# A change to a kernel

A Trainium2 kernel in Tile. Each change is traced through the code before it is run; then its result is given, and at the end why.

## The inputs

From the reference program:

~~~python
D_MODEL = 1024
BATCH = 1
SEQ = 1024
DEPTH = 1
GRID_W = 64
NA_WIDTH = D_MODEL // 2
NA_HEADS = 8
NA_HEAD_DIM = NA_WIDTH // NA_HEADS
WIN_ROWS_MAX = 8
WIN_COLS = 16
POOL_WIDTH = D_MODEL - NA_WIDTH
POOL_WINDOWS = (2, 4, 8, 16)
POOL_GROUPS = len(POOL_WINDOWS)
POOL_GROUP_DIM = POOL_WIDTH // POOL_GROUPS
MIX_WIDTH = NA_WIDTH + POOL_WIDTH
IN_WIDTH = 3 * NA_WIDTH + POOL_WIDTH
D_FF = -(-8 * D_MODEL // (3 * 256)) * 256
EPS = 1e-6
kernel_name = "hybrid_neighbourhood_attn_multiscale_pool_block"
_drawn_inputs = setup_inputs
def setup_inputs(seed: int = 0) -> dict:
    key = jax.random.key(seed)
    ks = jax.random.split(key, 14)
    f32 = jnp.float32
    nrm = lambda k, shape, fan_in: jax.random.normal(k, shape, f32) * fan_in ** -0.5
    gain = lambda k, shape: 1.0 + 0.02 * jax.random.normal(k, shape, f32)
    return {
        "x": jax.random.normal(ks[0], (BATCH, SEQ, D_MODEL), f32),
        "norm1_g": gain(ks[1], (DEPTH, D_MODEL)),
        "w_in": nrm(ks[2], (DEPTH, D_MODEL, IN_WIDTH), D_MODEL),
        "q_norm_g": gain(ks[3], (DEPTH, NA_HEAD_DIM)),
        "k_norm_g": gain(ks[4], (DEPTH, NA_HEAD_DIM)),
        "rpb": 0.1 * jax.random.normal(ks[5], (DEPTH, NA_HEADS, 2 * WIN_ROWS_MAX - 1, 2 * WIN_COLS - 1), f32),
        "w_pool": nrm(ks[6], (DEPTH, POOL_GROUPS, POOL_GROUP_DIM, POOL_GROUP_DIM), POOL_GROUP_DIM),
        "pool_scale": gain(ks[7], (DEPTH, POOL_WIDTH)),
        "w_out": nrm(ks[8], (DEPTH, MIX_WIDTH, D_MODEL), MIX_WIDTH),
        "norm2_g": gain(ks[9], (DEPTH, D_MODEL)),
        "w_gate": nrm(ks[10], (DEPTH, D_MODEL, D_FF), D_MODEL),
        "w_up": nrm(ks[11], (DEPTH, D_MODEL, D_FF), D_MODEL),
        "w_down": nrm(ks[12], (DEPTH, D_FF, D_MODEL), D_FF),
    }
def setup_inputs(seed=0):
    import zlib
    import numpy as np
    out = dict(_drawn_inputs(seed))
    spreads = {}
    factors = {'norm1_g': 4.401,
     'q_norm_g': 8.0,
     'k_norm_g': 8.0,
     'rpb': 17.868,
     'pool_scale': 4.978,
     'norm2_g': 12.57}
    for name, (base, spread) in spreads.items():
        noise = np.random.default_rng([zlib.crc32(name.encode()), seed]).standard_normal(out[name].shape)
        drawn = base * np.exp(spread * noise) if base else spread * noise
        out[name] = __import__('jax').numpy.asarray(drawn.astype(out[name].dtype))
    for name, factor in factors.items():
        out[name] = (out[name] * factor).astype(out[name].dtype)
    return out
~~~

## The kernel

This version passes the check below. Parts that the changes do not touch are left out, as marked.

~~~python
from contextlib import ExitStack
import concourse.bass as bass
import concourse.tile as tile
from concourse import mybir
from concourse._compat import with_exitstack
from concourse.masks import make_identity
F32 = mybir.dt.float32
F32R = mybir.dt.float32r
AF = mybir.ActivationFunctionType
ALU = mybir.AluOpType
AX = mybir.AxisListType
PSUM = bass.MemoryType.PSUM
P = 128
DM = 1024
T = 1024
KC = DM // P
NT = T // P
NPAIR = 4
HD = 64
DFF = 2816
NFC = DFF // P
EPS = 1e-6
NEG = -1.0e30
BIG = 3.0e38
CG0 = [0, 1, 3, 4]
COLPAT = [0, 1, 1, 2]
QR = [[0, 1], [0, 1, 2], [1, 2, 3], [2, 3]]
RQ = [[0, 1], [0, 1, 2], [1, 2, 3], [2, 3]]
BCOL = [0, 256, 256, 640]
BW = 896
LAG = 2
KE = 2
W0 = 42
KSS = 6
WARM = 17
CYC = [3, 3, 3, 4, 4, 4, 4, 4, 4, 4, 4, 5, 5, 5, 4, 4]
R0 = 22
FIRST = [3, 3, 4, 4, 4, 4, 4, 4, 4, 4, 4]
CYC3 = CYC
WCYC = [1] + [2] * 10 + [3]
POOL_W = [2, 4, 8, 16]
DGROUPS = [3, 4, 4]
NPF = NFC // 2
EARLY = 4
RING = 8
SLOTS = 45
@with_exitstack
def hybrid_block(ctx, tc, xT, xt, w1, wu, rpbx, wpool, wout, wgu, wd, g2, sm, out):
    nc = tc.nc
    cp = ctx.enter_context(tc.tile_pool(name="cp", bufs=1))
    sp = ctx.enter_context(tc.tile_pool(name="sp", bufs=SLOTS))
    tq = ctx.enter_context(tc.tile_pool(name="tq", bufs=3))
    mmp = ctx.enter_context(tc.tile_pool(name="mmp", bufs=4, space=PSUM))
    ssp = ctx.enter_context(tc.tile_pool(name="ssp", bufs=1, space=PSUM))
    ptp = ctx.enter_context(tc.tile_pool(name="ptp", bufs=2, space=PSUM))
    pop = ctx.enter_context(tc.tile_pool(name="pop", bufs=1, space=PSUM))
    def slot(dt, name, shape=None):
        return sp.tile(shape or [P, 1024], dt, tag="t4", name=name)
    def touch(a):
        nc.gpsimd.memset(a.bitcast(F32)[:, 0:1], 0.0)
    def bank(pool, name):
        return pool.tile([P, 512], F32, tag="b", name=name)
    sm_sb = cp.tile([P, 14], F32, name="sm_sb")
    g1_sb, psc_sb, gqk = sm_sb[:, 0:8], sm_sb[:, 8:12], sm_sb[:, 12:14]
    qscale = cp.tile([P, 1], F32, name="qscale")
    ident = cp.tile([P, P], F32, name="ident")
    make_identity(nc, ident)
    vx = cp.tile([P, NT], F32, name="vx")
    evx = cp.tile([P, NT], F32, name="evx")
    rstd = cp.tile([P, NT], F32, name="rstd")
    pin = pin_act = pin_dve = False
    def mm(*a, **k):
        i = nc.tensor.matmul(*a, **k)
        if pin:
            tc.keep_in_program_order(i)
    def tr(*a):
        i = nc.tensor.transpose(*a)
        if pin:
            tc.keep_in_program_order(i)
    def rsqrt(pool, y, v, n, nm):
        a = pool.tile([P, n], F32, name=f"rsq_{nm}", tag=f"rsq{n}")
        keep(nc.scalar.activation(a, v, AF.Ln))
        keep(nc.scalar.activation(y, a, AF.Exp, scale=-0.5))
        keepd(nc.vector.tensor_tensor(out=a, in0=y, in1=y, op=ALU.mult))
        keepd(nc.vector.scalar_tensor_tensor(out=a, in0=a, scalar=-0.5, in1=v, op0=ALU.mult, op1=ALU.mult))
        keepd(nc.vector.scalar_tensor_tensor(out=y, in0=a, scalar=1.5, in1=y, op0=ALU.add, op1=ALU.mult))
    def keep(i):
        if pin_act:
            tc.keep_in_program_order(i)
    def keepd(i):
        if pin_dve:
            tc.keep_in_program_order(i)
    def split(h, l, src):
        keep(nc.scalar.copy(h, src))
        keepd(nc.vector.tensor_tensor(out=l, in0=src, in1=h.bitcast(F32), op=ALU.subtract))
    raws = {}
    def fetch(key, src, shape, mk=None):
        name = "raw_" + "_".join(str(i) for i in key)
        raws[key] = mk(name) if mk else slot(F32, name, shape)
        nc.sync.dma_start(out=raws[key], in_=src)
    def cook(key, h, l):
        split(h, l, raws.pop(key))
    def mm3(ps, lh, ll, rh, rl, start, stop):
        mm(ps, lh, rh, start=start, stop=False)
        mm(ps, lh, rl, start=False, stop=False)
        mm(ps, ll, rh, start=False, stop=stop)
    xh, xl = [], []
    wp_h, wp_l = {}, {}
    def fetch_w1(p, kk):
        fetch(("w1", p, kk), w1[p, :, 2 * kk : 2 * kk + 2, :], [P, 2, 384])
    def fetch_first():
        w = slot(F32, "raw_w1_0_0", [P, 2, 384])
        x = slot(F32, "raw_x_0")
        raws["w1", 0, 0], raws["x", 0] = w, x
        nc.sync.dma_start(out=x[:, :512], in_=xT[0][:, :512])
        nc.sync.dma_start(out=w[:, 0], in_=w1[0, :, 0, :])
        nc.scalar.dma_start(out=sm_sb, in_=sm)
        nc.sync.dma_start(out=x[:, 512:], in_=xT[0][:, 512:])
        nc.sync.dma_start(out=w[:, 1], in_=w1[0, :, 1, :])
# ... lines 120 to 133 left out
    def cook_w1(p, kk):
        for _ in cook_w1_(p, kk):
            pass
    acc = None
    def cook_x_(k):
        nonlocal acc
# ... lines 140 to 143 left out
        for c in range(0, T, n):
            cs = slice(c, c + n)
            keep(nc.scalar.activation(h[:, cs], raw[:, cs], AF.Copy, scale=g1_sb[:, k : k + 1]))
            nc.vector.scalar_tensor_tensor(
# ... lines 148 to 151 left out
                op0=ALU.mult,
                op1=ALU.subtract,
            )
            yield
        sq = slot(F32, f"xsq_{k}")
        nc.scalar.activation(sq, raw, AF.Square)
        if k:
            m = 512 if k == KC - 1 else 0
            nc.gpsimd.tensor_tensor(out=acc[:, m:], in0=acc[:, m:], in1=sq[:, m:], op=ALU.add)
            if m:
                nc.vector.tensor_tensor(out=acc[:, :m], in0=acc[:, :m], in1=sq[:, :m], op=ALU.add)
# ... lines 163 to 166 left out
    def cook_x(k):
        for _ in cook_x_(k):
            pass
    kT, qT, vn, vs = {}, {}, {}, {}
    def proj_mm(p, t, ps, k):
        mm3(
            ps[:, :384],
            xh[k][:, t * P : t * P + P],
            xl[k][:, t * P : t * P + P],
            wp_h[p, k],
            wp_l[p, k],
            k == 0,
            k == KC - 1,
        )
    def proj_pass(p, t, ps, k, i):
        ts_ = slice(t * P, t * P + P)
        mm(
            ps[:, :384],
            (xl if i == 2 else xh)[k][:, ts_],
            (wp_l if i == 1 else wp_h)[p, k],
            start=k == 0 and i == 0,
            stop=k == KC - 1 and i == 2,
        )
    def proj_alloc(p):
        qf = slot(F32, f"qf_{p}")
        kh = slot(F32R, f"kh_{p}")
        kl = slot(F32R, f"kl_{p}")
        vnh = slot(F32R, f"vnh_{p}", [P, NT, P])
        vnl = slot(F32R, f"vnl_{p}", [P, NT, P])
        kT[p], qT[p], vn[p] = (kh, kl), qf, (vnh, vnl)
        for a in (qf, kh, kl, vnh[:, 0], vnl[:, 0]):
            touch(a)
    qks = {}
    y8s = {}
    def proj_stats(p, tt, pss, mid=None):
        v8 = tq.tile([P, 8], F32, name=f"v8_{p}_{tt}", tag="v8")
        y8 = tq.tile([P, 8], F32, name=f"y8_{p}_{tt}", tag="y8")
        y8s[p, tt] = y8
        for i, ps in enumerate(pss):
            t = 2 * tt + i
            sq = tq.tile([P, 256], F32, name=f"sq_{p}_{t}", tag="sq", bufs=2)
            keep(nc.scalar.activation(sq, ps[:, :256], AF.Square))
            s4 = tq.tile([P, 4], F32, name=f"s4_{p}_{t}", tag="s4")
            keepd(
                nc.vector.tensor_reduce(
                    out=s4, in_=sq.rearrange("p (h d) -> p h d", d=HD), axis=AX.X, op=ALU.add
                )
            )
            keepd(
                nc.vector.tensor_scalar(
                    out=v8[:, 4 * i : 4 * i + 4],
                    in0=s4,
                    scalar1=1.0 / HD,
                    scalar2=evx[:, t : t + 1],
# ... lines 221 to 223 left out
            )
        if mid:
            mid(p, tt, pss)
        rsqrt(tq, y8, v8, 8, f"q{p}_{tt}")
    def proj_norm(p, tt, pss):
        y8 = y8s.pop((p, tt))
        qk = []
        for i, ps in enumerate(pss):
            qn = tq.tile([P, 256], F32, name=f"qn_{p}_{2 * tt + i}", tag="qn", bufs=4)
# ... lines 233 to 242 left out
    def proj_vals(p, tt, pss):
        vnh, vnl = vn[p]
        for i, ps in enumerate(pss):
            t = 2 * tt + i
            keep(nc.scalar.activation(vnh[:, t, :], ps[:, 256:384], AF.Copy, scale=rstd[:, t : t + 1]))
            keepd(
                nc.vector.scalar_tensor_tensor(
# ... lines 250 to 253 left out
                    op0=ALU.mult,
                    op1=ALU.subtract,
                )
            )
    def proj_evac_a(p, tt, pss):
        proj_stats(p, tt, pss)
        proj_norm(p, tt, pss)
        proj_vals(p, tt, pss)
    def proj_evac_b(p, tt, pool=ptp):
        (kh, kl), qf = kT[p], qT[p]
        qk = qks.pop((p, tt))
        pt = bank(pool, f"qkt_{p}_{tt}")
        for s in range(2):
            for i in range(2):
                tr(
                    pt[:, s * 256 + i * P : s * 256 + i * P + P], qk[i][:, s * P : s * P + P], ident
                )
        c = slice(tt * 256, tt * 256 + 256)
        keep(nc.scalar.activation(qf[:, c], pt[:, 0:256], AF.Copy, scale=qscale))
        split(kh[:, c], kl[:, c], pt[:, 256:512])
    def proj_shift(p):
        vs[p] = tuple(slot(F32R, f"vs{n}_{p}", [P, 2, 4, P]) for n in "hl")
        for nat, sh in zip(vn[p], vs[p]):
            n4 = nat.bitcast(F32).rearrange("p (r c) n -> p r c n", c=2)
            s4 = sh.bitcast(F32)
            nc.sync.dma_start(out=s4[0:96, 0], in_=n4[32:128, :, 0, :])
            nc.sync.dma_start(out=s4[96:128, 0], in_=n4[0:32, :, 1, :])
            nc.sync.dma_start(out=s4[0:32, 1], in_=n4[96:128, :, 0, :])
            nc.sync.dma_start(out=s4[32:128, 1], in_=n4[0:96, :, 1, :])
    mixf = {}
    wps = []
    def u_pool(up, hook):
        ones = up.tile([P, P], F32, name="ones", bufs=1)
        nc.gpsimd.memset(ones, 1.0)
        edge = up.tile([P, 4, 16], F32, name="edge", bufs=1)
        for g, w in enumerate(POOL_W):
            h = w // 2
            for t in range(h):
                nc.gpsimd.memset(edge[:, g, t : t + 1], w / float(t + h))
            for t in range(1, h):
                nc.gpsimd.memset(edge[:, g, 8 + t : 9 + t], w / float(w - t))
        rb = slot(F32, "rstd_bc")
        for half in range(2):
            ps = bank(ssp, f"rb_{half}")
            dg = up.tile([P, 4, P], F32, name=f"dg_{half}", tag="dg", bufs=1)
            for i in range(4):
                t = 4 * half + i
                nc.vector.tensor_scalar(
                    out=dg[:, i], in0=ident, scalar1=rstd[:, t : t + 1], scalar2=None, op0=ALU.mult
                )
            mm(ps, ones, dg.rearrange("p i n -> p (i n)"), start=True, stop=True)
            nc.vector.tensor_copy(rb[:, half * 512 : half * 512 + 512], ps)
        us = {}
        def u_mm(g):
            wh, wl = wus[g]
            u = up.tile([P, T + 32], F32, name=f"u_{g}", tag="u")
            us[g] = u
            nc.gpsimd.memset(u[:, 0:16], 0.0)
            nc.gpsimd.memset(u[:, T + 16 : T + 32], 0.0)
            uv = u[:, 16 : 16 + T].rearrange("p (r k c e) -> p r c k e", r=4, k=4, c=8)
            rv = rb.rearrange("p (r c k e) -> p r c k e", r=4, c=8, k=4)
            for half in range(2):
# ... lines 316 to 320 left out
                for i in range(2):
                    R = 2 * half + i
# ... lines 323 to 325 left out
        def u_win(g):
# ... lines 327 to 331 left out
            while step < w:
                nx = up.tile([P, T + 32], F32, name=f"pw_{g}_{step}", tag="pw")
# ... lines 334 to 357 left out
            nc.vector.scalar_tensor_tensor(
                out=d, in0=cur[:, o : o + T], scalar=1.0 / w, in1=u[:, o : o + T], op0=ALU.mult, op1=ALU.subtract
            )
            split(dh, dl, d)
# ... lines 362 to 387 left out
    def fetch_wu(g):
        fetch(("wu", g), wu[g], [P, KC, P])
    def cook_wu(g):
        wus[g] = (slot(F32R, f"wuh_{g}", [P, KC, P]), slot(F32R, f"wul_{g}", [P, KC, P]))
        cook(("wu", g), *wus[g])
    sq_ = ExitStack()
    qp = sq_.enter_context(tc.tile_pool(name="qp", bufs=1))
    qbd = []
    for i in range(2):
        pair = []
        for s in "hl":
            q_ = qp.tile([P, 4, 2, 64], F32R, name=f"qbd{s}{i}")
            nc.gpsimd.memset(q_.bitcast(F32), 0.0)
            pair.append(q_)
        qbd.append(pair)
    su = ExitStack()
    up = su.enter_context(tc.tile_pool(name="up", bufs=2))
    fetch_first()
    warm = slot(F32R, "warm", [P, 256])
    nc.vector.memset(warm.bitcast(F32), 0.0)
    ps = bank(ptp, "warm_ps")
    for _ in range(WARM):
# ... lines 410 to 419 left out
    for i in range(4):
# ... lines 421 to 423 left out
        else:
            g = cook_w1_(0, 0)
            next(g)
            for _ in cook_x_(0):
                next(g, None)
        cook_x(2 * i + 1)
    pin_act = False
    one1 = up.tile([P, 1], F32, name="one1", bufs=1)
    nc.gpsimd.memset(one1, 1.0)
    fetch_wu(1)
    proj_alloc(0)
# ... lines 435 to 438 left out
    for k in range(KC):
# ... lines 440 to 454 left out
        if k == KSS:
            nc.vector.tensor_scalar(
                out=vx, in0=ss_ps, scalar1=1.0 / DM, scalar2=EPS, op0=ALU.mult, op1=ALU.add
            )
            nc.vector.tensor_scalar(out=evx, in0=vx, scalar1=EPS, scalar2=None, op0=ALU.mult)
            rsqrt(tq, rstd, vx, NT, "x")
            nc.vector.scalar_tensor_tensor(
                out=qscale, in0=gqk[:, 0:1], scalar=-(HD**-0.5), in1=gqk[:, 1:2], op0=ALU.mult, op1=ALU.mult
            )
    pin_act = pin_dve = True
    def pair(tt):
        pss = pj[2 * tt : 2 * tt + 2]
        proj_stats(0, tt, pss, proj_vals)
        proj_norm(0, tt, pss)
    def turn(tt):
        proj_evac_b(0, tt, (mmp, mmp, pop, ptp)[tt])
# ... lines 471 to 485 left out
    cook(("wp",), *wps)
    u_win = u_pool(up, lambda: turn(3))
    def attn_alloc(p):
        mf = slot(F32, f"mixf_{p}")
        mixf[p] = mf
        touch(mf)
        proj_shift(p)
    nbs = {}
    def load_bias(p, b):
        if b == 2:
            nbs[p, 2] = nbs[p, 1]
            return
        nb = ap.tile([P, BW], F32, name=f"nb_{p}_{b}", tag="nb", bufs=2)
        nc.sync.dma_start(out=nb, in_=rpbx[p, COLPAT[b]])
        nc.gpsimd.tensor_scalar(out=nb, in0=nb, scalar1=-1.0, scalar2=1.0, op0=ALU.mult, op1=ALU.mult)
        nbs[p, b] = nb
    def spread_q(p, b):
        qv = qT[p].rearrange("p (q b i) -> p q b i", q=4, b=4)
        bh, bl = qbd[b % 2]
        for qs in (slice(0, 2), slice(2, 4)):
            for j in range(2):
                pr = slice(64 * j, 64 * j + 64)
                nc.scalar.copy(bh[pr, qs, j, :], qv[pr, qs, b, :])
                nc.gpsimd.tensor_tensor(
                    out=bl[pr, qs, j, :],
                    in0=qv[pr, qs, b, :],
                    in1=bh[pr, qs, j, :].bitcast(F32),
                    op=ALU.subtract,
                )
    units = [(p, b, Q) for p in range(NPAIR) for b in range(4) for Q in range(4)]
    es, pos = {}, {}
    def scores(p, b, Q):
# ... lines 518 to 521 left out
        rs = QR[Q]
        n = len(rs) * P
        ps = bank(ssp, f"s_{p}_{b}_{Q}")
        rsl = slice(rs[0], rs[-1] + 1)
# ... lines 526 to 534 left out
        e = tp.tile([P, 384], F32, name=f"e_{p}_{b}_{Q}", tag="e", bufs=4)
        m = tp.tile([P, 1], F32, name=f"m_{p}_{b}_{Q}", tag="m")
        nc.vector.tensor_tensor_reduce(
# ... lines 538 to 543 left out
            op1=ALU.min,
            accum_out=m,
        )
        sm = tp.tile([P, 1], F32, name=f"sm_{p}_{b}_{Q}", tag="sm")
        nc.scalar.activation(e[:, :n], e[:, :n], AF.Exp, bias=m, scale=-1.0, accum_out=sm)
        r = tp.tile([P, 1], F32, name=f"r_{p}_{b}_{Q}", tag="r")
        nc.vector.reciprocal(r, sm)
        nc.gpsimd.tensor_scalar(
            out=e[:, :n], in0=e[:, :n], scalar1=r, scalar2=1.0, op0=ALU.mult, op1=ALU.mult
        )
        es[p, b, Q] = e
    def transposes(p, b, Q):
        e = es.pop((p, b, Q))
        rs = QR[Q]
        n = len(rs) * P
        pt = bank(ptp, f"pt_{p}_{b}_{Q}")
        for i in range(len(rs)):
            tr(pt[:, i * P : i * P + P], e[:, i * P : i * P + P], ident)
        at = [0, 1, 4, 7][Q]
        sel = slice(at, at + 2 * len(rs) - 1, 2)
        split(pthl[0][:, sel, :], pthl[1][:, sel, :], pt[:, :n].rearrange("p (r i) -> p r i", i=P))
    def values(p, b, R):
# ... lines 566 to 568 left out
        q0 = RQ[R][0]
        nq = len(RQ[R])
        if b == 0 or b == 3:
            vh, vl = (a[:, 2 * R + (b == 3), :] for a in vn[p])
# ... lines 573 to 586 left out
    def step(u):
        if u < len(units):
            p, b, Q = units[u]
            if b == 0 and Q == 0:
                attn_alloc(p)
            nxt = units[u + 4 - Q] if u + 4 - Q < len(units) else None
            if nxt and Q == 1:
                load_bias(*nxt[:2])
            if nxt and Q == 2:
                spread_q(*nxt[:2])
            scores(p, b, Q)
        if 0 <= u - LAG < len(units):
            transposes(*units[u - LAG])
        if 0 <= u - LAG - 1 < len(units):
            p, b, Q = units[u - LAG - 1]
            for R in ((), (0,), (1,), (2, 3))[Q]:
                values(p, b, R)
    late = []
    def flush():
        while late:
            proj_evac_b(late.pop(), 3)
# ... lines 608 to 651 left out
    def alloc_mix(cs, hfs=(0, 1)):
        if len(cs) == 2:
            for hf in hfs:
                for nm in range(2):
                    s_ = slot(F32R, f"mx_{cs[0]}_{hf}_{nm}", [P, 2, 512])
                    for i, c in enumerate(cs):
                        mix[c, hf, nm] = s_[:, i]
        else:
            for nm in range(2):
                s_ = slot(F32R, f"mx_{cs[0]}_{nm}")
                for hf in range(2):
                    mix[cs[0], hf, nm] = s_[:, 512 * hf : 512 * hf + 512]
    def split_mix(c, hf, eh=nc.scalar, el=nc.gpsimd):
        src = mixf[c][:, 512 * hf : 512 * hf + 512]
        h, l = mix[c, hf, 0], mix[c, hf, 1]
        if eh is nc.scalar:
            eh.copy(h, src)
        else:
            eh.tensor_copy(h, src)
        el.tensor_tensor(out=l, in0=src, in1=h.bitcast(F32), op=ALU.subtract)
    def first_mix(cs):
        alloc_mix(cs, (0,))
        split_mix(cs[0], 0, nc.gpsimd, nc.vector)
        split_mix(cs[1], 0, nc.scalar, nc.vector)
    def first_wo(kk):
# ... lines 677 to 690 left out
    def fetch_wo(c2, nh):
        fetch(("wo", c2, nh), wout[c2, nh], [P, 2, 512])
    def cook_wo(c2, nh):
        ts_ = [slot(F32R, f"wo_{c2}_{nh}_{nm}", [P, 2, 512]) for nm in range(2)]
        raw = raws.pop(("wo", c2, nh))
        for i in range(2):
            split(ts_[0][:, i], ts_[1][:, i], raw[:, i])
        for i in range(2):
            for nm in range(2):
                wo[2 * c2 + i, nh, nm] = ts_[nm][:, i]
    def w_out(t, nh, cs, n):
        ps = bank(mmp, f"pw_{t}_{nh}_{n}")
        ns = slice(nh * 512, nh * 512 + 512)
        ts_ = slice(t % 4 * P, t % 4 * P + P)
        hf = t // 4
        for i, c in enumerate(cs):
            mm3(
                ps,
                mix[c, hf, 0][:, ts_],
                mix[c, hf, 1][:, ts_],
                wo[c, nh, 0],
                wo[c, nh, 1],
                i == 0,
                i == len(cs) - 1,
            )
            yield
        nc.vector.tensor_tensor(out=x2[t][:, ns], in0=ps, in1=x2[t][:, ns], op=ALU.add)
    six = (4, 5, 6, 7, 0, 1)
    eight = six + (2, 3)
    x2 = []
    def g_dense():
        for p in range(1, 4):
            yield from g_proj(p)
        for cs in ((4, 5), (6, 7), (0, 1)):
            alloc_mix(cs, (1,))
        x2.extend(slot(F32, f"x2_{t}") for t in range(NT))
        for t in range(4):
            nc.sync.dma_start(out=x2[t], in_=xt[t])
        yield "wo"
        gs = [w_out(t, 0, six, 0) for t in range(3)]
        for i in range(len(six)):
            for g in gs:
                next(g)
                yield
        for g in gs:
            next(g, None)
        for c2 in (2, 3):
            fetch_wo(c2, 1)
# ... lines 739 to 742 left out
        cook_wo(0, 1)
        for c2 in (1,):
            fetch_wo(c2, 0)
            fetch_wo(c2, 1)
        for t in range(4):
            for i, _ in enumerate(w_out(t, 1, six, 0)):
                if i % 3 == 2 and t < 3:
                    split_mix(six[2 * t + i // 3], 1, nc.scalar, (nc.gpsimd, nc.vector)[i // 3])
                yield
            nc.sync.dma_start(out=x2[4 + t], in_=xt[4 + t])
            if t == 1:
                cook_wo(1, 0)
                alloc_mix((2,))
                split_mix(2, 0)
            if t == 2:
                cook_wo(1, 1)
                split_mix(2, 1)
        for t in (4, 5):
            gs[t - 4] = w_out(t, 0, eight, 2)
            for _ in six:
                next(gs[t - 4])
                yield
        tail.extend(gs[:2])
    tail = []
    def run(n):
        for _ in range(n):
            if next(dense, "end") in ("wo", "end"):
                return True
        return False
    dense = g_dense()
    pin = True
    run(R0)
    u_win(3)
    su.close()
    sa = ExitStack()
    ap = sa.enter_context(tc.tile_pool(name="ap", bufs=1))
    tp = sa.enter_context(tc.tile_pool(name="tp", bufs=3))
    pthl = [ap.tile([P, 10, P], F32R, name=f"pt_{h}") for h in "hl"]
    load_bias(0, 0)
    spread_q(0, 0)
    for u in range(len(units) + LAG + 1):
        if u % 16 == 14:
            flush()
        step(u)
        if u < 11:
            run(FIRST[u])
        elif u < 43:
            run((CYC if u < 27 else CYC3)[(u - 11) % 16])
        elif u == 43:
            run(1000)
        elif u > W0:
            run(WCYC[min(u - W0 - 1, len(WCYC) - 1)])
    run(1000)
    pin = False
    sa.close()
    sq_.close()
    alloc_mix((3,))
    for hf in range(2):
        split_mix(3, hf)
    for t in range(4):
        for nh in range(2):
            for _ in w_out(t, nh, (2, 3), 1):
                pass
    for g in tail:
        for _ in g:
            pass
    rg = ctx.enter_context(tc.tile_pool(name="rg", bufs=RING))
    dp = ctx.enter_context(tc.tile_pool(name="dp", bufs=1, space=bass.MemoryType.DRAM))
    x2d = [dp.tile([P, DM], F32, name=f"x2d_{t}") for t in range(NT)]
    gsd = [dp.tile([7, P, 512], F32, name=f"gsd_{f}") for f in range(NPF)]
    g2b = slot(F32, "g2b")
    nc.sync.dma_start(out=g2b, in_=g2.to_broadcast([P, DM]))
    banks2 = (ptp, ptp, pop)
    nbk = 0
    ACTO = {}
    h2 = {}
    def act_op(o):
        ACTO[o] = [
            [slot(F32R, f"b{o}_{q}_{nm}", [P, 2, 512]) for nm in "hl"] for q in range(2)
        ]
    def turn_op(o, tt, srcs):
        nonlocal nbk
        ts_ = slice(tt % 2 * 256, tt % 2 * 256 + 256)
        for q in range(2):
            pt = bank(banks2[nbk % 3], f"ht_{o}_{tt}_{q}")
            nbk += 1
            for s in range(2):
                for i in range(2):
                    k = 2 * q + s
                    tr(
                        pt[:, s * 256 + i * P : s * 256 + i * P + P], srcs[i][:, k * P : k * P + P], ident
                    )
            hi, lo = ACTO[o][q]
            split(hi[:, :, ts_], lo[:, :, ts_], pt.rearrange("p (s n) -> p s n", s=2))
    def norm2(tt):
        v = tq.tile([P, 2], F32, name=f"v2_{tt}", tag="v2")
        y = tq.tile([P, 2], F32, name=f"y2_{tt}", tag="y2")
        for i in range(2):
            t = 2 * tt + i
            h2[t] = slot(F32, f"h2_{t}")
            ss = tq.tile([P, 1], F32, name=f"s2_{t}", tag="s2")
            nc.scalar.activation(h2[t], x2[t], AF.Square, accum_out=ss)
            nc.vector.tensor_scalar(
                out=v[:, i : i + 1], in0=ss, scalar1=1.0 / DM, scalar2=EPS, op0=ALU.mult, op1=ALU.add
            )
        rsqrt(tq, y, v, 2, f"h{tt}")
        for i in range(2):
            t = 2 * tt + i
            nc.vector.scalar_tensor_tensor(
                out=h2[t], in0=x2[t], scalar=y[:, i : i + 1], in1=g2b, op0=ALU.mult, op1=ALU.mult
            )
            nc.scalar.dma_start(out=x2d[t], in_=x2[t])
        if tt < 2:
            for o, j in (("11", 0), ("21", 1)):
                turn_op(o, tt, [h2[2 * tt + i][:, 512 * j : 512 * j + 512] for i in range(2)])
            return
        t2 = slot(F32, f"t2_{tt}", [P, 2, 512])
        lows, highs = [], []
        for i in range(2):
            t = 2 * tt + i
            a, b_ = h2.pop(t - 4), h2.pop(t)
            a0, a1, b0, b1 = a[:, :512], a[:, 512:], b_[:, :512], b_[:, 512:]
            nc.vector.tensor_tensor(out=a0, in0=b0, in1=a0, op=ALU.subtract)
            nc.vector.tensor_tensor(out=t2[:, i], in0=b1, in1=a0, op=ALU.subtract)
            nc.gpsimd.tensor_tensor(out=b0, in0=b1, in1=b0, op=ALU.subtract)
            nc.gpsimd.tensor_tensor(out=a1, in0=a1, in1=t2[:, i], op=ALU.subtract)
            lows.append((a0, a1))
            highs.append((b0, b1))
        src = {
            "t2": [t2[:, 0], t2[:, 1]],
            "t3": [h[0] for h in highs],
            "t1": [h[0] for h in lows],
            "22": [h[1] for h in highs],
            "t4": [h[1] for h in lows],
        }
        for o in src:
            turn_op(o, tt - 2, src[o])
    MF = [(m, f) for f in range(NPF) for m in range(2)]
    raww, sums, wop = {}, {}, {}
    def fetch_w(i):
        m, f = MF[i]
        raww[i] = []
        for j in range(2):
            r = slot(F32, f"raw_{'gu'[m]}_{f}_{j}", [P, 2, 512])
            nc.sync.dma_start(out=r, in_=wgu[m, f, j])
            raww[i].append(r)
    def sum_w(i):
        m, f = MF[i]
        r0, r1 = raww[i]
        sa = slot(F32, f"sa_{m}_{f}", [P, 2, 512])
        sb = slot(F32, f"sb_{m}_{f}", [P, 2, 512])
        s1, s4, s2, s3 = sb[:, 0], sb[:, 1], sa[:, 0], sa[:, 1]
        tt = nc.gpsimd.tensor_tensor
        tt(out=s1, in0=r0[:, 1], in1=r1[:, 1], op=ALU.add)
        tt(out=s2, in0=s1, in1=r0[:, 0], op=ALU.subtract)
        tt(out=s3, in0=r0[:, 0], in1=r0[:, 1], op=ALU.subtract)
        tt(out=s4, in0=r1[:, 0], in1=s2, op=ALU.subtract)
        sums[i] = {
            "11": r0[:, 0], "12": r1[:, 0], "22": r1[:, 1], "s1": s1, "s2": s2, "s3": s3, "s4": s4
        }
    def cook_w(i, o):
        w = rg.tile([P, 2, 512], F32R, tag="w", name=f"w_{i}_{o}")
        wop[i, o] = w
        split(w[:, 0], w[:, 1], sums[i][o])
    def product(i, ps, wo_, bo, chain, parts=range(4)):
        w = wop.pop((i, wo_))
        for k in range(4):
            h, l = ACTO[bo][k // 2]
            sl = slice(k * P, k * P + P)
            ops = ((w[:, 0, sl], h[:, k % 2]), (w[:, 0, sl], l[:, k % 2]), (w[:, 1, sl], h[:, k % 2]))
            for n, (x, y) in enumerate(ops):
                mm(
                    ps,
                    x,
                    y,
                    start=k == n == 0 and not chain,
                    stop=k == 3 and n == 2,
                    skip_group_check=chain,
                )
    res = {}
    def new_res(i):
        m, f = MF[i]
        res[i] = [slot(F32, f"{'gu'[m]}r_{f}_{c}", [P, 2, 512]) for c in range(2)]
    def add(out, ps, b_):
        nc.vector.tensor_tensor(out=out, in0=ps, in1=b_, op=ALU.add)
    def settle(i, c, l, src):
        if i % 2 == 0:
            nc.scalar.activation(res[i][c][:, l], src, AF.Silu)
        else:
            g = res[i - 1][c][:, l]
            eng = nc.vector if c == l == 0 else nc.gpsimd
            eng.tensor_tensor(out=res[i][c][:, l], in0=src, in1=g, op=ALU.mult)
    def first(i, ps):
        new_res(i)
        product(i, ps, "11", "11", False)
        nc.scalar.copy(res[i][0][:, 1], ps)
    def second(i, ps):
        product(i, ps, "12", "21", True)
        settle(i, 0, 0, ps)
    def rest(i, y, z, w, mid=None):
        a, b_ = res[i]
        u2, u3 = a[:, 1], b_[:, 1]
        ps = bank(y, f"y_{i}")
        product(i, ps, "s2", "t2", False)
        add(u2, ps, u2)
        pz = bank(z, f"z_{i}")
        product(i, pz, "s3", "t3", False)
        add(u3, pz, u2)
        pw = bank(w, f"w_{i}")
        product(i, pw, "s1", "t1", False)
        add(u3, pw, u3)
        settle(i, 1, 1, u3)
        if mid:
            mid()
        product(i, pz, "22", "t4", True)
        add(b_[:, 0], pz, u2)
        settle(i, 1, 0, b_[:, 0])
        product(i, pw, "s4", "22", True)
        add(u2, pw, u2)
        settle(i, 0, 1, u2)
    def park(i):
        f = MF[i][1]
        a, b_ = res[i]
        sa = slot(F32, f"ga_{f}", [P, 2, 512])
        sb = slot(F32, f"gb_{f}", [P, 2, 512])
        tt = nc.gpsimd.tensor_tensor
        tt(out=sa[:, 0], in0=a[:, 1], in1=b_[:, 1], op=ALU.add)
        tt(out=sa[:, 1], in0=sa[:, 0], in1=a[:, 0], op=ALU.subtract)
        tt(out=sb[:, 0], in0=a[:, 0], in1=a[:, 1], op=ALU.subtract)
        tt(out=sb[:, 1], in0=b_[:, 0], in1=sa[:, 1], op=ALU.subtract)
        d = gsd[f].rearrange("o p n -> p o n")
        nc.gpsimd.dma_start(out=d[:, 0:1], in_=a[:, 0:1])
        nc.gpsimd.dma_start(out=d[:, 1:3], in_=b_)
        nc.gpsimd.dma_start(out=d[:, 3:5], in_=sa)
        nc.gpsimd.dma_start(out=d[:, 5:7], in_=sb)
        del res[i], res[i - 1]
    OPS = ("11", "s2", "s3", "s1", "12", "22", "s4")
    for o in ("11", "21"):
        act_op(o)
    norm2(0)
    norm2(1)
    for i in range(EARLY):
        fetch_w(i)
        sum_w(i)
    for i in range(2):
        cook_w(i, "11")
        cook_w(i, "12")
    for nh in range(2):
        for t in range(6 - 2 * nh, 8):
            for _ in w_out(t, nh, eight, 2):
                pass
    for i in range(2, EARLY):
        cook_w(i, "11")
        cook_w(i, "12")
    for o in ("t2", "t3", "t1", "22", "t4"):
        act_op(o)
    norm2(2)
    norm2(3)
    xs = [bank(mmp, f"x_{i}") for i in range(EARLY)]
    for i in range(EARLY):
        first(i, xs[i])
    for i in range(EARLY):
        second(i, xs[i])
    ring = (mmp, mmp, ssp, mmp, mmp)
    nrk = 0
    for i in range(EARLY):
        for o in ("s2", "s3", "s1", "22", "s4"):
            cook_w(i, o)
        three = []
        for _ in range(3):
            three.append(ring[nrk % 5])
            nrk += 1
        rest(i, *three)
        if i % 2:
            park(i)
    sets = ((mmp, mmp, mmp, mmp), (ptp, ssp, ptp, pop))
    for i in range(EARLY, len(MF)):
        fetch_w(i)
        sum_w(i)
        for o in OPS:
            cook_w(i, o)
        x, *yzw = sets[i % 2]
        ps = bank(x, f"x_{i}")
        first(i, ps)
        rest(i, *yzw, mid=lambda: second(i, ps))
        if i % 2:
            park(i)
    u2t = [slot(F32, f"u2_{c}", [P, 2, 512]) for c in range(2)]
    U2 = [u2t[c // 2][:, c % 2] for c in range(4)]
    def quad(c, i, l):
        return x2[c + 4 * i][:, 512 * l : 512 * l + 512]
    f0 = 0
    for gi, gn in enumerate(DGROUPS):
        last = gi == len(DGROUPS) - 1
        halves = [(f0 + n, min(2, gn - n)) for n in range(0, gn, 2)]
        wq = {}
        def quads(*qs):
            for q in qs:
                r, cc = int(q[0]) - 1, int(q[1]) - 1
                wq[q] = []
                for p0, n in halves:
                    w = slot(F32, f"raw_d_{q}_{p0}", [P, 2, 512])
                    nc.sync.dma_start(out=w[:, :n], in_=wd[r, cc, :, p0 : p0 + n])
                    wq[q].append(w[:, :n])
        def block_sums():
            for nm in ("t1", "t2", "t4"):
                wq[nm] = [slot(F32, f"d{nm}_{p0}", [P, 2, 512])[:, :n] for p0, n in halves]
            sub = lambda o, a, b_: nc.gpsimd.tensor_tensor(out=o, in0=a, in1=b_, op=ALU.subtract)
            wq["t3"] = wq["12"]
            for o, a, b_ in (
                ("t1", "12", "11"), ("t2", "22", "t1"), ("t3", "22", "12"), ("t4", "21", "t2")
            ):
                for x in range(len(halves)):
                    sub(wq[o][x], wq[a][x], wq[b_][x])
        def load(o, bo):
            out = []
            for x, (p0, n) in enumerate(halves):
                r = slot(F32, f"raw_a{o}_{p0}", [P, 2, 512])
                for y in range(n):
                    nc.sync.dma_start(out=r[:, y], in_=gsd[p0 + y][o])
                a = [slot(F32R, f"a{o}_{p0}_{nm}", [P, 2, 512])[:, :n] for nm in "hl"]
                b_ = [
                    rg.tile([P, 2, 512], F32R, tag="w", name=f"db{bo}_{p0}_{nm}")[:, :n] for nm in "hl"
                ]
                split(*a, r[:, :n])
                split(*b_, wq[bo][x])
                out += [(*(z[:, y] for z in a), *(z[:, y] for z in b_)) for y in range(n)]
            return out
        def down(ps, c, ops, chain, n0=0, n1=512):
            sl = slice(c * P, c * P + P)
            for y, (ah, al, bh, bl) in enumerate(ops):
                three = ((ah, bh), (ah, bl), (al, bh))
                for n, (a, b_) in enumerate(three):
                    mm(
                        ps,
                        a[:, sl],
                        b_[:, n0:n1],
                        start=y == n == 0 and not chain,
                        stop=y == gn - 1 and n == 2,
                        skip_group_check=chain,
                    )
        def ship(c, i, l, n0=0, n1=512):
            t = c + 4 * i
            ns = slice(512 * l + n0, 512 * l + n1)
            nc.sync.dma_start(out=out[t][:, ns], in_=x2[t][:, ns])
        A, B = sets
        pin = last
        pa = [bank(A[c], f"pa_{gi}_{c}") for c in range(4)]
        quads("11")
        ops = load(0, "11")
        quads("21")
        ops2 = load(1, "21")
        quads("12", "22")
        block_sums()
        if gi == 0:
            for t in range(NT):
                x2[t] = slot(F32, f"x2r_{t}")
                nc.sync.dma_start(out=x2[t], in_=x2d[t])
        for c in range(4):
            down(pa[c], c, ops, False)
# ... lines 1103 to 1112 left out
        for c in range(4):
# ... lines 1114 to 1116 left out
            if last:
                for i, l in ((1, 1), (1, 0), (0, 1)):
                    q = quad(c, i, l)
                    nc.gpsimd.tensor_tensor(out=q, in0=q, in1=U2[c], op=ALU.add)
        pa = [bank(A[c], f"pc_{gi}_{c}") for c in range(4)]
        ops = load(5, "t3")
# ... lines 1123 to 1139 left out
        for c in range(4):
            step_ = 256 if last and c == 3 else 512
            for n0 in range(0, 512, step_):
                n1 = n0 + step_
# ... lines 1144 to 1149 left out
def _tau(a):
    return a.reshape(4, 4, 8, 8, -1).transpose(0, 2, 1, 3, 4).reshape(T, -1)
def _bias_layout(np, rpb):
# ... lines 1153 to 1157 left out
    for b, pat in ((0, 0), (1, 1), (3, 2)):
        for Q in (0, 1, 3):
            rs = QR[Q]
            n = np.arange(len(rs) * P)
            key_row = (rs[0] + n // P) * 4 + n // 8 % 4
            key_col = (CG0[b] + n // 32 % 4) * 8 + n % 8
            row, col = 4 * Q + rq, 16 * b + 8 * cg + c8
            r0, c0 = np.clip(row - 4, 0, 8)[:, None], np.clip(col - 8, 0, 48)[:, None]
            ok = (key_row >= r0) & (key_row < r0 + 8) & (key_col >= c0) & (key_col < c0 + 16)
            ri = np.where(ok, key_row - row[:, None] + 7, 15)
            ci = np.where(ok, key_col - col[:, None] + 15, 31)
            for pr in range(NPAIR):
                out[pr, pat, :, BCOL[Q] : BCOL[Q] + n.size] = pad[(2 * pr + j)[:, None], ri, ci]
    return out
def kernel(
    x, norm1_g, w_in, q_norm_g, k_norm_g, rpb, w_pool, pool_scale, w_out, norm2_g, w_gate, w_up, w_down
):
# ... lines 1175 to 1181 left out
    wu = w[:, :, 3].transpose(2, 1, 0, 3)
    col = lambda a: np.asarray(a)[0].reshape(2, 4, P, NFC // 2, 2, P).transpose(3, 0, 2, 4, 1, 5)
    small = [np.asarray(norm1_g)[0].reshape(KC, P), np.asarray(pool_scale)[0].reshape(4, P)]
    small += [np.tile(np.asarray(g)[0], 2)[None] for g in (q_norm_g, k_norm_g)]
# ... lines 1186 to 1199 left out
    args = [
        nc.dram_tensor(f"in_{n}", a.shape, mybir.dt.from_np(a.dtype), kind="ExternalInput").ap()
        for n, a in arrays.items()
    ]
    out = nc.dram_tensor("out_x", (NT, P, DM), F32, kind="ExternalOutput").ap()
# ... lines 1205 to 1213 left out
~~~

## The check

Each version is built for the chip and then run in the instruction-level simulator with its race detector on. The run must end, and the outputs must be finite and agree with the reference within bounds. A version can fail by a data race, a semaphore race, a deadlock, NaN or inf, wrong values, a read of memory that it has not written, or a refusal by the build. The simulator fills memory that was never written with NaN and refuses most reads of bytes that still belong to an earlier tile. Tile gives a tile its slot at its first write; tiles of one tag take their slots in the order in which the code first writes them, while other ready work may be reordered; a deadlock over slots is found when the kernel is built.

## Change 1, to the kernel above

~~~diff
--- before.py
+++ after.py
@@ -890,19 +890,20 @@
         m, f = MF[i]
         r0, r1 = raww[i]
         sa = slot(F32, f"sa_{m}_{f}", [P, 2, 512])
-        sb = slot(F32, f"sb_{m}_{f}", [P, 2, 512])
-        s1, s4, s2, s3 = sb[:, 0], sb[:, 1], sa[:, 0], sa[:, 1]
+        s1, s2 = sa[:, 0], sa[:, 1]
         tt = nc.gpsimd.tensor_tensor
         tt(out=s1, in0=r0[:, 1], in1=r1[:, 1], op=ALU.add)
         tt(out=s2, in0=s1, in1=r0[:, 0], op=ALU.subtract)
-        tt(out=s3, in0=r0[:, 0], in1=r0[:, 1], op=ALU.subtract)
-        tt(out=s4, in0=r1[:, 0], in1=s2, op=ALU.subtract)
+        tt(out=r0[:, 1], in0=r0[:, 0], in1=r0[:, 1], op=ALU.subtract)
         sums[i] = {
-            "11": r0[:, 0], "12": r1[:, 0], "22": r1[:, 1], "s1": s1, "s2": s2, "s3": s3, "s4": s4
+            "11": r0[:, 0], "12": r1[:, 0], "22": r1[:, 1], "s1": s1, "s2": s2, "s3": r0[:, 1], "s4": r1[:, 0]
         }
     def cook_w(i, o):
-        w = rg.tile([P, 2, 512], F32R, tag="w", name=f"w_{i}_{o}")
+        w = slot(F32R, f"w_{i}_{o}", [P, 2, 512])
         wop[i, o] = w
+        if o == "s4":
+            x = sums[i]["12"]
+            nc.gpsimd.tensor_tensor(out=x, in0=x, in1=sums[i]["s2"], op=ALU.subtract)
         split(w[:, 0], w[:, 1], sums[i][o])
     def product(i, ps, wo_, bo, chain, parts=range(4)):
         w = wop.pop((i, wo_))
@@ -922,7 +923,9 @@
     res = {}
     def new_res(i):
         m, f = MF[i]
-        res[i] = [slot(F32, f"{'gu'[m]}r_{f}_{c}", [P, 2, 512]) for c in range(2)]
+        res[i] = [
+            rg.tile([P, 2, 512], F32, tag="w", name=f"{'gu'[m]}r_{f}_{c}") for c in range(2)
+        ]
     def add(out, ps, b_):
         nc.vector.tensor_tensor(out=out, in0=ps, in1=b_, op=ALU.add)
     def settle(i, c, l, src):
@@ -963,8 +966,7 @@
     def park(i):
         f = MF[i][1]
         a, b_ = res[i]
-        sa = slot(F32, f"ga_{f}", [P, 2, 512])
-        sb = slot(F32, f"gb_{f}", [P, 2, 512])
+        sa, sb = res[i - 1]
         tt = nc.gpsimd.tensor_tensor
         tt(out=sa[:, 0], in0=a[:, 1], in1=b_[:, 1], op=ALU.add)
         tt(out=sa[:, 1], in0=sa[:, 0], in1=a[:, 0], op=ALU.subtract)
@@ -1016,15 +1018,26 @@
         if i % 2:
             park(i)
     sets = ((mmp, mmp, mmp, mmp), (ptp, ssp, ptp, pop))
-    for i in range(EARLY, len(MF)):
+    AHEAD = 2
+    for i in range(EARLY, EARLY + AHEAD):
         fetch_w(i)
         sum_w(i)
-        for o in OPS:
-            cook_w(i, o)
+    for o in OPS:
+        cook_w(EARLY, o)
+    for i in range(EARLY, len(MF)):
+        if i + AHEAD < len(MF):
+            fetch_w(i + AHEAD)
+            sum_w(i + AHEAD)
         x, *yzw = sets[i % 2]
         ps = bank(x, f"x_{i}")
         first(i, ps)
+        if i + 1 < len(MF):
+            for o in OPS[:4]:
+                cook_w(i + 1, o)
         rest(i, *yzw, mid=lambda: second(i, ps))
+        if i + 1 < len(MF):
+            for o in OPS[4:]:
+                cook_w(i + 1, o)
         if i % 2:
             park(i)
     u2t = [slot(F32, f"u2_{c}", [P, 2, 512]) for c in range(2)]
~~~

### Trace

1. The hunks in order.
   - `sum_w`: `sb` is gone. `s1, s2` sit in `sa`, s3 overwrites `r0[:, 1]`, and s4 is to overwrite `r1[:, 0]`. Tag `t4`, 45 slots.
   - `cook_w`: the `w` tile moves from `rg` (tag `w`, 8 slots) to tag `t4`. For `"s4"` a GpSimd subtract is added in place on `sums[i]["12"]`.
   - `new_res`: the two result tiles move from `t4` to `rg`, tag `w`.
   - `park`: `sa, sb = res[i - 1]` replaces two `t4` tiles.
   - Main loop: weights are fetched and summed two trips ahead. Cooks of trip i+1 are split around `rest(i)`.

2. Values in `sum_w`. Old: s1 = r0[1]+r1[1], s2 = s1−r0[0], s3 = r0[0]−r0[1], s4 = r1[0]−s2. In the new code s1 reads `r0[:, 1]` before `tt(out=r0[:, 1], ...)` overwrites it, and no entry of `sums` wants the old `r0[:, 1]`. The values hold.

3. s4 in place: is `"12"` cooked before it is overwritten? Early trips call `cook_w(i, "12")` long before the loop with `"s4"`. The main loop uses OPS order, where `"12"` is entry 4 and `"s4"` entry 6. The split of `"12"` therefore reads first, and the tracked write-after-read orders the subtract behind it. `sums[i]["s2"]` is still intact in `sa[:, 1]`. Closed. The operands are fp32 SBUF, legal on GpSimd.

4. `park` into `res[i - 1]`. The last readers of the gate tiles are the four `settle(i, ...)` calls, all before `park(i)`. `sa[:, 0] = a[:, 1]+b_[:, 1]` reads only `res[i]`, as do the other inputs apart from `sa` itself. The DMAs store the same seven blocks. Closed by `a, b_ = res[i]` being distinct tiles from `res[i - 1]`.

5. Ring `w` in the early part. First writes in code order: `first(0..3)` write the four `res[i][0]` tiles. Then `rest(0..3)` write each `res[i][1]` through `add(u3, pz, u2)`. That is 8 tiles for 8 slots, and `park(1)` releases four. No shortage. Each ring tile is 4 KiB, as before.

6. Tag `t4` at the early part is the heavier question, since `w` tiles now share its ordered queue. Sizes: each `act_op(o)` makes 2 × 2 = 4 tiles, so seven operands make 28. All 28 are read by products up to the last trip, so none is released early.

7. First writes of `t4` in code order from `g2b`:
   - g2b; h2_0, h2_1, b11 (4), b21 (4); h2_2, h2_3 (`norm2(0)`, `norm2(1)`).
   - For i = 0..3: two raws and one `sa`, 12 tiles.
   - w_0_11, w_0_12, w_1_11, w_1_12; after the `w_out` calls, w_2_* and w_3_*. 8 tiles in all.
   - `norm2(2)`: h2_4, h2_5, t2_2, then the 20 tiles of t2, t3, t1, 22, t4.
   - `norm2(3)`: h2_6, h2_7, t2_3.
   - Only then `cook_w(i, o)` for `("s2", "s3", "s1", "22", "s4")`.

8. Before `norm2(2)`, can raw tiles be placed while `mix` and `wo` still hold slots? Those are released by the remaining `w_out` calls. These need no new `t4` tile and are free to be reordered, with `pin = False`. Progress is possible.

9. `norm2(2)` most favourably: `first(i)` and `second(i)` run early. ACTO 11 and 21 are complete, the four mmp banks suffice, and the result tiles have ring slots. All eight `w` tiles are then released. h2_4, h2_5, t2_2, h2_0, h2_1, x2_4 and x2_5 are also released once transposed or stored. The 20 operand tiles can thus be placed.

10. The state when h2_6 wants its slot, at `nc.scalar.activation(h2[t], x2[t], AF.Square, accum_out=ss)` with t = 6, taking every possible release as done:
    - ACTO: 28.
    - raws: r0 and r1 for i = 0..3: 8.
    - `sa` for i = 0..3: 4.
    - g2b: 1 (read by the multiply in `norm2(3)`).
    - h2_2, h2_3: 2 (popped as `h2.pop(t - 4)` in `norm2(3)`).
    - x2_6, x2_7: 2 (read by that same activation, the multiply and the store).
    Total 45, equal to `SLOTS = 45`. h2_6 would be the 46th.

11. Can any of the 45 be released without h2_6?
    - r0 still awaits the cook of `"s3": r0[:, 1]`.
    - r1 awaits `"22": r1[:, 1]` and `"s4": r1[:, 0]`.
    - `sa` awaits `"s1"` and `"s2"`.
    Each of those is a `split` into `w = slot(F32R, f"w_{i}_{o}", [P, 2, 512])`, a `t4` tile whose first write follows h2_6, h2_7 and t2_3 in code order. It cannot take a slot ahead of them. h2_2, h2_3, g2b and x2_6, x2_7 wait on `norm2(3)`. ACTO waits for products of trips up to 21. Nothing is releasable.

12. The same count must not condemn the version before, so it is resolved here. There r0 is finished after its sums and the cook of `"11"`, leaving r1 4, `sa` 4, `sb` 4: also 12 and also 45 in total. The escape there is the separate ring. `first(i)` products free the four `w_i_11` tiles, so s2, s3, s1 and 22 of trip 0 can be cooked into `rg` out of order with tag `t4`. That releases `sa` 0 and r1 of trip 0, exactly two slots for h2_6 and h2_7, after which x2_6, x2_7 and g2b go. The change removes this escape: cooks now queue in `t4` behind h2_6, and r0 is held by s3.

13. Does the freedom of the ring (now holding results) help instead? `rest(0)` needs `wop[0, "s2"]`, itself behind h2_6. Results leaving `t4` release nothing, because in the old order they were placed only after t2_3. No help.

14. Remaining place, the main loop: `cook_w(i + 1, o)` precedes every `first(i + 1)`, and trip 4 is cooked before the loop. `lambda: second(i, ps)` is called inside the same trip, so its `ps` is right. The fetches for i+2 stop at `len(MF)`. Names and values hold there. The down phase takes four ring tiles per `load` from eight. Neither place is reached if the build stops at step 10.

15. The omitted lines (parts of `g_dense`, `proj_stats` and others) do not enter the count, since `norm2`, `act_op`, `sum_w` and `cook_w` are printed whole. Weighing: arithmetic, ring order and `park` are sound. The one fault is a slot cycle in `t4`. h2_6 waits for a slot held by raws and sums, whose last readers wait for slots queued behind h2_6. It stands even under the most favourable reordering and would be met at build. The forecast is a deadlock over slots.

Verdict before the run: it deadlocks (chance of passing: 4 in 100).

### Result

The version deadlocked.

~~~text
DeadlockException: Deadlock detected!
Tile h2_6_4556 (needed by I-4558, InstActivation from kernel.py::844) is waiting for a slot of tag 't4' of pool 'sp' (bufs=45); all of that tag's slots are held by b11_0_h_4119, b11_0_l_4120, b11_1_h_4121, b11_1_l_4122, b21_0_h_4123, b21_0_l_4124, b21_1_h_4125, b21_1_l_4126, b22_0_h_4447, b22_0_l_4448, b22_1_h_4449, b22_1_l_4450, bt1_0_h_4443, bt1_0_l_4444, bt1_1_h_4445, bt1_1_l_4446, bt2_0_h_4435, bt2_0_l_4436, bt2_1_h_4437, bt2_1_l_4438, bt3_0_h_4439, bt3_0_l_4440, bt3_1_h_4441, bt3_1_l_4442, bt4_0_h_4451, bt4_0_l_4452, bt4_1_h_4453, bt4_1_l_4454, g2b_4117, h2_2_4177, h2_3_4181, raw_g_0_0_42 [cut]
If the tiles on a line above must be live at the same time, raise bufs= for their tag or give some of them another tag.
  line 1221, in kernel: with tile.TileContext(nc, schedule_with_timeline_sim=True) as tc:
~~~

## Trying a fix

Steps 10 to 12 found this fault. The message has `h2_6` waiting for tag `t4` of pool `sp`, `bufs=45`; its printed holders, 28 operands, `g2b`, `h2_2` and `h2_3`, match step 10, and the rest is cut. Keeping `h2_6` and `h2_7` in the ring breaks the cycle without removing look-ahead.

~~~diff
--- before.py
+++ after.py
@@ -840,5 +840,5 @@
         for i in range(2):
             t = 2 * tt + i
-            h2[t] = slot(F32, f"h2_{t}")
+            h2[t] = slot(F32, f"h2_{t}") if t < 6 else rg.tile([P, DM], F32, tag="w", name=f"h2_{t}")
             ss = tq.tile([P, 1], F32, name=f"s2_{t}", tag="s2")
             nc.scalar.activation(h2[t], x2[t], AF.Square, accum_out=ss)
~~~

With `h2_6` and `h2_7` in `rg`, the multiply releases `x2_6`, `x2_7` and `g2b`, leaving 42 before `t2_3`; afterwards 40 slots stay held and five cooks fit. The ring takes two h2 tiles, four first results and two second results, eight in all. Its new order makes `first(0)` follow both squares, but these need only finished `x2` tiles. The main loop peaks at 28+3+3+7+4 = 45, with consumed weights releasable. A hidden cycle there is the remaining risk. Chance of passing: 76 in 100.

The patched version passed the check.

The run confirms that the patched version builds and passes; it was not run on a chip. The patch cures the slot cycle and keeps every hunk of the change. The result tiles, though, now queue behind `h2_6` and `h2_7` in the ring. "makes `first(0)` follow both squares" is too wide: only its copy into the result tile does, its matmuls need not. The multiply alone does not release `x2_6` and `x2_7` either: their stores to `x2d` must also have read them. The run does not test the main loop's 45 count alone.

## Why change 1 failed

Tag `t4` gives its slots in code order of first writes. A tile cannot get a slot whose release needs a read that writes into a tile further down the same queue. The first-write rule comes from the stated check, and the build's refusal bears it out. Before the change the separate ring protected these lines: cooks could run ahead of the `t4` queue and release sources held there, although the total at that point was also 45.

On a chip. The build stops while the instructions are being ordered, so no program exists and nothing reaches a chip.

The trace in hindsight. Steps 10 and 11 decided the case and hold. Step 12 explains why the same total passed before the change: what counted was the escape through the ring. Step 8 assumed that the `w_out` work could drain first, and the message bears that out, since it shows all five late operands in their slots. Steps 5 and 14 concern places that the failing build did not get through. The patched version runs both, but with two more tiles at the head of the ring, so step 5's first eight tiles become ten and the last two, the second results of trips 2 and 3, wait for releases. The pass shows that this order and the main loop's work together, not each count by itself.

To carry over. When a tile moves from its own ring into a shared tag, check whether its first writes now queue behind a tile that can only get a slot once those writes' sources are released. Count the holders at that tile, and find what escape the old ring gave, even if the total of live tiles is unchanged.
